# A change to a kernel

A Trainium2 kernel in raw Bass. Each change is traced through the code before it is run; then its result is given, and at the end why.

## The inputs

From the reference program:

~~~python
D_MODEL = 1024
BATCH = 1
SEQ = 512
DEPTH = 1
D_DN = 512
DN_HEADS = 4
DN_HEAD_DIM = 128
CONV_WIDTH = 4
CHUNK = 64
D_ATT = 512
ATT_HEADS = 8
ATT_HEAD_DIM = 64
DILATED_PATTERNS = ((128, 1), (512, 4), (2048, 16))
N_BUCKETS = 32
MAX_DISTANCE = 2048
D_MIX = D_DN + D_ATT
D_IN = 4 * D_DN + 2 * DN_HEADS + 4 * D_ATT
EPS = 1e-6
HEAD_DIM = 64
SWA_HEADS = 8
SWA_KV_HEADS = 2
SWA_GROUP = SWA_HEADS // SWA_KV_HEADS
WINDOW = 128
DIFF_HEADS = 4
DIFF_VDIM = 2 * HEAD_DIM
BLOCK = 128
D_FF = 2816
CONV_WIDTH_2 = 3
RMS_EPS = 1e-6
NEG_INF = -1e30
SWA_Q = SWA_HEADS * HEAD_DIM
SWA_KV = SWA_KV_HEADS * HEAD_DIM
DIFF_QK = DIFF_HEADS * 2 * HEAD_DIM
DIFF_V = DIFF_HEADS * DIFF_VDIM
IN_COLS = SWA_Q + 2 * SWA_KV + 2 * DIFF_QK + DIFF_V + 2 * D_MODEL
_drawn_inputs = setup_inputs
def setup_inputs(seed=0):
    out = dict(first_inputs(seed))
    for name, value in second_inputs(seed + 1).items():
        if name != "x":
            out[name + "_2"] = value
    return out
def setup_inputs(seed=0):
    import zlib
    import numpy as np
    out = dict(_drawn_inputs(seed))
    spreads = {}
    factors = {'q_norm_w': 8.0,
     'k_norm_w': 8.0,
     'norm1_g_2': 8.0,
     'swa_sinks_2': 159.012,
     'diff_lambda_2': 2.68,
     'diff_subln_g_2': 30.997,
     'norm2_g_2': 8.0,
     'conv_b_2': 24.741,
     'final_g_2': 22.953}
    for name, (base, spread) in spreads.items():
        noise = np.random.default_rng([zlib.crc32(name.encode()), seed]).standard_normal(out[name].shape)
        drawn = base * np.exp(spread * noise) if base else spread * noise
        out[name] = __import__('jax').numpy.asarray(drawn.astype(out[name].dtype))
    for name, factor in factors.items():
        out[name] = (out[name] * factor).astype(out[name].dtype)
    return out
~~~

## The kernel

This version passes the check below. Parts that the changes do not touch are left out, as marked.

~~~python
import math
from contextlib import ExitStack
import numpy as np
import concourse.bass as bass
from concourse import mybir
F32 = mybir.dt.float32
F32R = mybir.dt.float32r
ACT = mybir.ActivationFunctionType
ALU = mybir.AluOpType
P = 128
SEQ = 512
D = 1024
KT = D // P
TT = SEQ // P
D_DN, DN_H = 512, 4
ATT_H, HD = 8, 64
# ... lines 17 to 21 left out
BLK = 2048
# ... lines 23 to 31 left out
C_ID, C_ONE, C_INVD, C_INVH, C_BLK, C_TRIU, C_STRIU, C_NM0, C_NMT0, C_LVL = range(10)
# ... lines 33 to 71 left out
def build(nc, a, out, toep):
    with ExitStack() as ctx:
# ... lines 74 to 80 left out
        def sb(name, shape, dt=F32):
            return at(name, shape, dt)[0]
        top[0] = (nc.sbuf_base + 31) // 32 * 32
        raw = [sb(f"raw{s}", [P, BLK]) for s in range(2)]
        whi = [sb(f"whi{s}", [P, BLK], F32R) for s in range(2)]
        wlo = [sb(f"wlo{s}", [P, BLK], F32R) for s in range(2)]
        split_at = top[0]
        hh = sb("h_hi", [P, KT, SEQ], F32R)
        hl = sb("h_lo", [P, KT, SEQ], F32R)
# ... lines 90 to 96 left out
        def m(n):
            return mats[:, n, :]
# ... lines 99 to 103 left out
        qcol, kcol, nw1, dncol, subcol = sc[:, 24:25], sc[:, 25:26], sc[:, 26:34], sc[:, 34:35], sc[:, 35:36]
        g1c, g2c, gfc = sc[:, 36:44], sc[:, 44:52], sc[:, 52:60]
        csil = sc[:, 60:68]
        beta, gdec, gc, egc, tail, bege, glst = (sc[:, 80 + 16 * k:96 + 16 * k] for k in range(7))
# ... lines 108 to 113 left out
        def col(name, n=0):
            return colA[:, ROWS_A[name] + n:ROWS_A[name] + n + 1]
        top[0] = U
        qkv = sb("dn_qkv", [P, 12, SEQ])
        zs = sb("dn_z", [P, 4, SEQ])
        gate = sb("att_gate", [P, 4, SEQ])
        qk_att = sb("att_qk", [P, 8, SEQ])
# ... lines 121 to 126 left out
        cv = [sb(f"conv{s}", [P, SEQ]) for s in range(2)]
# ... lines 128 to 142 left out
        toe = [sb(f"toe{h}", [P, SEQ]) for h in range(ATT_H)]
# ... lines 144 to 149 left out
        ktail = sb("dn_ktail", [P, TT, DN_H, P])
        vb = sb("dn_vb", [P, TT, DN_H, P])
        attnT = sb("dn_attnT", [P, TT, DN_H, P])
        Dk = [sb(f"dn_D{s}", [P, DN_H, P]) for s in range(2)]
        state = sb("dn_state", [P, DN_H, P])
        ends.append(top[0])
        X = at("dn_X", [P, TT, DN_H, P], offset=split_at)[0]
        XT = at("dn_XT", [P, TT, DN_H, P], offset=split_at + 8192)[0]
# ... lines 158 to 167 stand in the diff
        top[0] = U
# ... lines 169 to 202 left out
        bank = [ctx.enter_context(nc.psum_tensor(f"bank{b}", [P, SEQ], F32)) for b in range(8)]
        def four(ap):
            return ap.rearrange("p (h i) -> p h i", h=4)
        def over(ap, n=P):
            return ap.rearrange("p (h o) -> p h o", o=1).to_broadcast([P, 4, n])
# ... lines 208 to 213 left out
        S = Signals()
        def before(tag, what):
            n = int(tag[1])
            if tag[0] == "n":
                return n if what == "rs" else KT * n - KT * (n > 0 and what == "aff")
            return (n - 1) * (4 if what in ("out", "hi", "lo") else 32)
        class Chain:
            def __init__(self, eng, name):
                self.eng, self.sem, self.n = eng, S[name], 0
            def __call__(self, ins):
                ins.then_inc(self.sem, 1)
# ... lines 225 to 232 left out
        w_up = a["w_up_2"][0].rearrange("(k p) c -> p k c", p=P)
# ... lines 234 to 250 stand in the diff
            return range(before // 8, after // 8)
        block = ctx.enter_context(nc.Block())
        @block.sync
        def _(sp):
            def weights(n, dsts, i=0):
                s, use = n % 2, n // 2 + i
                if n >= 2:
                    sp.wait_ge(S["hi_ready"], n - 1 + 2 * i)
                    sp.wait_ge(S["lo_ready"], n - 1 + 2 * i)
                for dst, src in dsts(raw[s]):
                    sp.dma_start(dst, src).then_inc(S[f"raw_full{s}"], 16)
            def cols(w, c, width=256):
                def dsts(r):
                    v = r[:, :].rearrange("p (k c) -> p k c", k=KT)
                    return [(v[:, 4 * h:4 * h + 4, 0:width], w[:, 4 * h:4 * h + 4, bass.ds(c, width)])
                            for h in range(2)]
                return dsts
            sp.dma_start(mats[:, C_ID, :], a["k_mats"][:, 0:P]).then_inc(S["x_in_ident"], 16)
# ... lines 269 to 275 stand in the diff
            for j in range(4):
                weights(N_S1 + j, cols(w_out, 256 * j))
# ... lines 278 to 313 left out
        def start_xt(pool, c):
# ... lines 315 to 317 left out
            pool.tensor_tensor(XT[:, c], XT[:, c], each(ident), ALU.add).then_inc(S["dn_xt0"], 1)
        @block.gpsimd
        def _(pool):
            pool.dma_start(relT[:, :], a["rel_bias"].rearrange("h b -> b h"), allow_slow_non_contiguous=True).then_inc(S["in_rel"], 16)
            pool.dma_start(onehot[:, :], a["k_onehot"]).then_inc(S["in_rel"], 16)
            pool.dma_start(logm[:, :], a["k_logm"].to_broadcast([ATT_H, SEQ + P])).then_inc(S["in_rel"], 16)
            pool.dma_start(rowsM[:, :], a["b_ada_2"].rearrange("o (j p) -> (o j) p", p=P)).then_inc(S["in_rowsM"], 16)
            def lo(n, i=0):
                s = n % 2
                pool.wait_ge(S["hi_ready"], n + 1 + 2 * i)
                pool.tensor_tensor(wlo[s][:, :], raw[s][:, :], whi[s][:, :].bitcast(F32), ALU.subtract)\
                    .then_inc(S["lo_ready"], 1)
            def ada_load(p):
                c, kt = divmod(p, KT)
                pool.dma_start(ada_w[p % 2][:, :], a["w_ada_2"][0, kt * P:(kt + 1) * P, c * D:(c + 1) * D])\
# ... lines 333 to 343 left out
            for n in range(S0_BLOCKS):
                lo(n + 1)
                if n == 3:
# ... lines 347 to 366 stand in the diff
                    pool.wait_ge(S["g_ready"], 1)
                    pool.wait_ge(S["in_masks"], 16)
                if c >= 2:
                    pool.wait_ge(S["dn_grow"], c - 1)
# ... lines 371 to 376 stand in the diff
            pool.wait_ge(S["att_out"], 4)
            pool.dma_start(abase[:, :], a["k_alibi"]).then_inc(S["in_alibi"], 16)
            for n in range(N_S1 + 2, N_S2 + 10):
                lo(n)
# ... lines 381 to 438 left out
        FILL = {dil_steps: (S0_BLOCKS, 25, 32), swa_steps: (N_S2 + 9, GATE_T, 32), diff_steps: (N_S2 + 9, GATE_T, 16)}
        def steps_before(steps, w):
            return steps(w - 1) if w or steps is diff_steps else 0
        def tiles_done(steps, w):
            _, T, units = FILL[steps]
# ... lines 444 to 451 left out
        def evac(eng, T, i=0):
            eng.wait_ge(S[f"evac{T % 4}"], T // 4 + 1 + i)
        @block.tensor
        def _(pe):
            def bank_free(T, i=0):
                if T >= 4:
                    pe.wait_ge(S[f"evac{T % 4}"], T // 4 + i)
            def three(ps, lo, wcol, h_hi, h_lo, start, stop):
# ... lines 460 to 462 left out
                return pe.matmul(ps, wl, h_hi, start=False, stop=stop)
            def gemm(n, T, us=(0, 1), acts=None, ks=KT, stride=256, first=0, ready=None, i=0):
                ah, al = acts or (hh, hl)
                pe.wait_ge(S["lo_ready"], n + 1 + 2 * i)
# ... lines 467 to 478 stand in the diff
                    bank_free(T + k, i)
                    for kt in range(ks):
                        mm = three(ring(T + k)[:, :], n % 2, kt * stride + u * P + first,
                                   ah[:, kt, :], al[:, kt, :], kt == 0, kt == ks - 1)
                    mm.then_inc(S["tile_ready"], 1)
            def norm_sum(tag, b, kt):
                pe.wait_ge(S["rms_sq"], before(tag, "sq") + kt + 1)
                pe.matmul(bank[b][:, :], m(C_INVD), (sq if tag == "n0" else nsq)[kt % 2][:, :],
                          start=kt == 0, stop=kt == KT - 1).then_inc(S["rms_sum"], 1)
# ... lines 488 to 525 left out
            for n in range(S0_BLOCKS):
                if n == 0:
# ... lines 528 to 534 stand in the diff
                        if k == 0:
                            pe.wait_ge(S["brow_ready"], 2)
                        if k >= 2:
# ... lines 538 to 545 stand in the diff
                    mm.then_inc(S["ba_tr"], 1)
# ... lines 547 to 558 left out
            pe.wait_ge(S["v_ready"], 4)
# ... lines 560 to 566 stand in the diff
                units = list(units)
# ... lines 568 to 570 left out
                def qk(g):
                    if g >= len(maps):
                        return
                    if g >= 2:
                        pe.wait_ge(S["att_s"], before(tag, "s") + g - 1)
# ... lines 576 to 578 left out
                def turn(w):
                    pe.wait_ge(S["att_p"], before(tag, "p") + w + 1)
                    if w >= 2:
                        pe.wait_ge(S["att_pT"], before(tag, "pT") + w - 1)
# ... lines 583 to 617 left out
            pe.wait_ge(S["in_masks"], 16)
# ... lines 619 to 625 stand in the diff
                    pe.wait_ge(S["dn_dtb"], c - 1)
                pe.matmul(bank[c % 2][:, :], m(C_ONE), P1[:, c % 2].rearrange("p h i -> p (h i)"), start=True, stop=True)\
# ... lines 628 to 633 stand in the diff
                if c >= 1:
                    pe.wait_ge(S["dn_at"], 2 * c)
                tok = slice(c * P, (c + 1) * P)
                for h in range(DN_H):
# ... lines 638 to 641 left out
                for b, f in ((4, 4), (7, 8)):
# ... lines 643 to 645 left out
                        pe.wait_ge(S["dn_x"], c)
# ... lines 647 to 652 stand in the diff
                    mm = pe.transpose(bank[7][:, h * P:(h + 1) * P], AT[:, c, h, :], ident)
# ... lines 654 to 678 left out
            for c in range(TT):
                pe.wait_ge(S["dn_upd"], 4 * (N_LVL - 1) + c + 1)
                if c >= 1:
                    pe.wait_ge(S["dn_u"], c)
                    pe.wait_ge(S["dn_w"], c)
                for h in range(DN_H):
                    pe.matmul(bank[6][:, h * P:(h + 1) * P], XT[:, c, h, :], vb[:, c, h, :], start=True, stop=True)
# ... lines 686 to 691 stand in the diff
                    pe.wait_ge(S["dn_s"], c)
# ... lines 693 to 702 stand in the diff
                    pe.wait_ge(S["dn_u"], 4)
                    pe.wait_ge(S["dn_w"], 4)
# ... lines 705 to 724 stand in the diff
            norm_sum("n1", 2, 6)
            norm_sum("n1", 2, 7)
            gemm(N_S2, T_S2, ready=(S["rms_lo"], before("n1", "lo") + 1))
# ... lines 728 to 806 left out
        def _(act):
            link = Chain(act, "act_chain")
# ... lines 809 to 830 left out
            act.dma_start(dtb, a["dt_bias"].to_broadcast([P, DN_H])).then_inc(S["in_small"], 16)
            act.dma_start(alog, a["a_log"].to_broadcast([P, DN_H])).then_inc(S["in_small"], 16)
# ... lines 833 to 837 left out
            def hi(n, i=0):
                s = n % 2
                act.wait_ge(S[f"raw_full{s}"], 32 * (n // 2 + 1) + 32 * i)
                slot_free(act, n, i)
                act.activation(whi[s][:, :], raw[s][:, :], ACT.Copy).then_inc(S["hi_ready"], 1)
            def squares(tag, kt, src, buf):
                if kt >= 2:
                    act.wait_ge(S["rms_sum"], before(tag, "sum") + kt - 1)
                act.activation(buf[kt % 2][:, :], src, ACT.Square).then_inc(S["rms_sq"], 1)
            def rsqrt(ps, y, yy, done):
                act.preload_act_table_set("natural_log_exp_and_others")
                link(act.activation(yy, ps, ACT.Ln, bias=eps))
                link(act.activation(y, yy, ACT.Exp, scale=-0.5))
                act.activation(yy, y, ACT.Square).then_inc(S[done], 1)
            act.wait_ge(S["scal_done"], 1)
            for kt in range(KT):
                act.wait_ge(S["xT_ready"], kt + 1)
                squares("n0", kt, xT[:, kt, :], sq)
# ... lines 856 to 861 stand in the diff
            act.wait_ge(S["scal_done"], 2)
# ... lines 863 to 869 stand in the diff
                    act.dma_start(toep, brow[:, :].rearrange("h (o x) -> h o x", o=1).to_broadcast([ATT_H, P, SEQ + P]))\
                        .then_inc(S["toep_out"], 16)
                ts = tiles_of(n)
# ... lines 873 to 887 stand in the diff
                    act.activation(sq[k % 2][:, :], src, ACT.Square).then_inc(S["sq_done"], 1)
                if n >= 1:
                    for k in norm_of(n - 1):
                        act.wait_ge(S["sum_done"], k + 1)
# ... lines 892 to 898 stand in the diff
                    act.activation(sl, sl, ACT.Ln, bias=1.0)
# ... lines 900 to 902 left out
            def attention(tag, units, tail):
# ... lines 904 to 907 left out
                def exps(w):
                    if w >= len(units):
                        return
                    for g in range(M * w, M * w + M):
                        n = maps[g]["k"].shape[-1]
                        stat = st[g % 4]
                        act.wait_ge(S["att_s"], before(tag, "s") + g + 1)
# ... lines 915 to 935 left out
            attention("a1", units_a1(), lambda w: gate_tiles(dil_steps, w))
# ... lines 937 to 939 left out
            for c in range(TT):
# ... lines 941 to 945 left out
                for h in range(DN_H):
                    ins = act.activation(Dk[c % 2][:, h, :], bank[c % 2][:, h * P:(h + 1) * P], ACT.Relu,
# ... lines 948 to 952 left out
                for h in range(DN_H):
                    ps = bank[4][:, h * P:(h + 1) * P]
                    act.activation(kbe[:, c, h, :], ps, ACT.Copy, scale=bege[:, 4 * c + h:4 * c + h + 1])
                    ins = act.activation(ktail[:, c, h, :], ps, ACT.Copy, scale=tail[:, 4 * c + h:4 * c + h + 1])
                ins.then_inc(S["dn_kv"], 1)
                act.wait_ge(S["dn_ktr"], 2 * c + 2)
                for h in range(DN_H):
                    ins = act.activation(vb[:, c, h, :], bank[7][:, h * P:(h + 1) * P], ACT.Copy,
                                         scale=beta[:, 4 * c + h:4 * c + h + 1])
                ins.then_inc(S["dn_kv"], 1)
            for T in range(29, 33):
                evac(act, T)
            act.activation(zs[:, :, :], zs[:, :, :], ACT.Silu).then_inc(S["gate_silu"], 1)
            act.activation(gate[:, :, :], gate[:, :, :], ACT.Silu).then_inc(S["gate_silu"], 1)
            act.preload_act_table_set("natural_log_exp_and_others")
# ... lines 968 to 1010 stand in the diff
                        act.wait_ge(S["tile_ready"], T + 1)
                        for k in range(2):
                            r = slice(64 * k, 64 * k + 64)
                            ins = act.activation(q_a2[r, t, :], ring(T)[r, :], ACT.Copy,
                                                 scale=HD ** -0.5 / SWA_SLOPES[2 * t + k])
                        ins.then_inc(S[f"evac{T % 4}"], 1)
                    elif j in (3, 4):
                        act.wait_ge(S["tile_ready"], T + 1)
                        act.activation(q_a3[:, t - 6, :], ring(T)[:, :], ACT.Copy,
                                       scale=HD ** -0.5 / DIFF_SLOPES[t - 6]).then_inc(S[f"evac{T % 4}"], 1)
# ... lines 1021 to 1043 left out
            for k in range(KT):
                act.activation(hh[:, k, :], branch_out(k), ACT.Copy).then_inc(S["att_hi"], 1)
            for j in range(4):
# ... lines 1047 to 1051 left out
                for q in (2 * j, 2 * j + 1):
                    act.wait_ge(S["merged_ready"], q + 1)
                    act.activation(mh[:, q, :], mS[q % 2][:, :], ACT.Copy).then_inc(S["mg_hi"], 1)
            for j in range(4):
                hi(N_S4 + j + 1)
# ... lines 1057 to 1073 stand in the diff
            hi(N_S6 + 10)
            for kt in range(KT):
                act.wait_ge(S["x3_ready"], kt + 1)
                squares("n3", kt, xT[:, kt, :], nsq)
            act.wait_ge(S["rms_sum"], before("n3", "sum") + KT)
            rsqrt(bank[0][:, :], nry[0][:, :], nry[1][:, :], "rms_rs")
            for t in range(TT):
                act.wait_ge(S["y_tr"], 2 * t + 1)
                act.activation(y_tok[:, t, 0:512], bank[(2 * t + 1) % 8][:, :], ACT.Copy).then_inc(S["y_out0"], 1)
        @block.vector
        def _(dve):
            link = Chain(dve, "dve_chain")
            def rest(dst, src, high, done):
                return dve.tensor_tensor(dst, src, high.bitcast(F32), ALU.subtract).then_inc(S[done], 1)
            def newton(ps, y, yy, done=None):
                ins = dve.scalar_tensor_tensor(yy, ps, eps, yy, op0=ALU.add, op1=ALU.mult)
                if done:
                    ins.then_inc(S[done[0]], 1)
                    dve.wait_ge(S[done[0]], done[1])
                else:
                    link(ins)
                link(dve.scalar_tensor_tensor(yy, yy, -3.0, y, op0=ALU.add, op1=ALU.mult))
# ... lines 1096 to 1112 left out
            def norm_h(tag, g, z, buf):
                for kt in range(KT + 1):
                    if 2 <= kt < KT:
                        dve.wait_ge(S["rms_lo"], before(tag, "lo") + kt - 1)
                    if kt < KT:
                        dve.scalar_tensor_tensor(buf[kt % 2][:, :], xT[:, kt, :], g[:, kt:kt + 1], z,
                                                 op0=ALU.mult, op1=ALU.mult).then_inc(S["rms_hf"], 1)
                    if kt >= 1:
                        dve.wait_ge(S["rms_hi"], before(tag, "hi") + kt)
                        rest(hl[:, kt - 1, :], buf[(kt - 1) % 2][:, :], hh[:, kt - 1, :], "rms_lo")
# ... lines 1123 to 1129 left out
            for k in range(2):
                ins = dve.tensor_tensor_reduce(out=lamrow[:, 128 * k:128 * k + 64], in0=lamrow[:, 128 * k:128 * k + 64],
# ... lines 1132 to 1139 left out
            def ada():
# ... lines 1141 to 1145 left out
                if kt == 0:
                    if c >= 2:
                        dve.wait_ge(S["ada_fold"], c - 1)
                    ins = dve.tensor_scalar(acc, ada_w[p % 2][:, :], csil[:, 0:1], None, ALU.mult)
                else:
                    dve.wait_ge(S["ada_piece"], p)
                    ins = dve.scalar_tensor_tensor(acc, ada_w[p % 2][:, :], csil[:, kt:kt + 1], acc, op0=ALU.mult, op1=ALU.add)
                ins.then_inc(S["ada_piece"], 1)
# ... lines 1154 to 1172 stand in the diff
                        dve.wait_ge(S["tile_ready"], T + 1)
                        dst = qk_att[:, T - 13, :] if n < 11 else v_att[:, T - 21, :]
                        dve.tensor_copy(dst, ps[:, :]).then_inc(S[f"evac{T % 4}"], 1)
                for _ in range(ADA_STEP.get(n, 0)):
                    ada()
                if n >= 1:
                    for k in norm_of(n - 1):
                        dve.wait_ge(S["rs_done"], k + 1)
                        newton(bank[2 + k % 2][:, :], ry[k % 2][:, :], ryy[k % 2][:, :], ("nt_done", k + 1))
                        if k < 8:
                            t, g = qkv[:, k, :], -0.5 * P ** -0.5 if k < 4 else -0.5
                        else:
# ... lines 1185 to 1191 stand in the diff
                    link(dve.tensor_tensor(x4(sa), ba_tok[:, :, 4:8],
                                           dtb.rearrange("p (o h) -> p o h", o=1).to_broadcast([P, TT, DN_H]), ALU.add))
# ... lines 1194 to 1200 stand in the diff
                                             ea.rearrange("p (o h) -> p o h", o=1).to_broadcast([P, TT, DN_H]),
# ... lines 1202 to 1205 left out
            def attention(tag, units, bias_wait, tail):
# ... lines 1207 to 1210 left out
                def scores(w):
                    if w >= len(units):
                        return
                    if w >= 2:
                        dve.wait_ge(S["att_p"], before(tag, "p") + w - 1)
                    for g in range(M * w, M * w + M):
# ... lines 1217 to 1224 left out
                        if mp["sink"] is None:
                            ins = dve.tensor_scalar(stat[:, 1:2], stat[:, 0:1], -mp["slope"], None, ALU.mult)
                        else:
                            ins = dve.tensor_scalar(stat[:, 1:2], stat[:, 0:1], mp["sink"], -mp["slope"], ALU.max, ALU.mult)
                        ins.then_inc(S["att_s"], 1)
                def probs(w):
                    n = units[w]["n"] * P
                    p = p_[w % 2][:, 0:n]
                    for k in range(M):
# ... lines 1234 to 1240 left out
                        if k == 0:
                            if w >= 2:
                                dve.wait_ge(S["att_t"], before(tag, "t") + w - 1)
                            ins = dve.tensor_scalar(p, s, stat[:, 3:4], None, ALU.mult)
# ... lines 1245 to 1276 left out
            for g, row, scale in ((g1c, ROWS_A["norm1_g"], 8), (g2c, ROWS_A["norm2_g"], 32)):
                link(dve.scalar_tensor_tensor(g, modc[:, scale:scale + 8], 1.0, colA[:, row:row + 8], op0=ALU.add, op1=ALU.mult))
                ins = dve.tensor_scalar(g, g, -0.5, None, ALU.mult)
# ... lines 1280 to 1285 left out
            for c in range(TT):
                four_c = slice(4 * c, 4 * c + 4)
                tok = slice(c * P, (c + 1) * P)
# ... lines 1289 to 1307 left out
                dve.tensor_tensor(X[:, c], X[:, c], each(ident), ALU.add).then_inc(S["dn_x"], 1)
            def masked(l, c):
                dve.wait_ge(S["dn_p1"], 4 * l + c + 1)
                dve.tensor_tensor(P1[:, c], four(bank[c % 2][:, :]), each(m(C_LVL + l)), ALU.mult).then_inc(S["dn_p1s"], 1)
            def update(l, c):
# ... lines 1313 to 1315 left out
                dve.tensor_tensor(XT[:, c], XT[:, c], four(bank[4 + c % 2][:, :]), ALU.subtract).then_inc(S["dn_upd"], 1)
# ... lines 1317 to 1322 left out
            for c in range(TT):
                dve.wait_ge(S["dn_uw"], c + 1)
# ... lines 1325 to 1359 stand in the diff
                    dve.wait_ge(S["tile_ready"], T + 1)
                    dve.tensor_tensor(xT[:, kt, :], xT[:, kt, :], ring(T)[:, :], ALU.add).then_inc(S[f"evac{T % 4}"], 1)
            dve.wait_ge(S["rms_rs"], before("n1", "rs") + 1)
# ... lines 1363 to 1365 left out
            for j in range(9):
                for T in (T_S2 + 2 * j, T_S2 + 2 * j + 1):
                    t = T - T_S2
                    ps = ring(T)
                    if j in (2, 5, 6, 7, 8):
                        dve.wait_ge(S["tile_ready"], T + 1)
                    if t == 4:
                        for g in range(2):
                            for half in range(2):
                                ins = dve.tensor_copy(k_a2[64 * half:64 * half + 64, g, :], ps[64 * g:64 * g + 64, :])
                        ins.then_inc(S[f"evac{T % 4}"], 1)
# ... lines 1377 to 1474 left out
    toep = nc.dram_tensor("bias_rows", (ATT_H, P, SEQ + P), F32, kind="Internal").ap()
# ... lines 1476 to 1478 left out
~~~

## The check

Each version is built for the chip and then run in the instruction-level simulator with its race detector on. The run must end, and the outputs must be finite and agree with the reference within bounds. A version can fail by a data race, a semaphore race, a deadlock, NaN or inf, wrong values, a read of memory that it has not written, or a refusal by the build. The simulator fills memory that was never written with NaN and refuses most reads of bytes that still belong to an earlier tile. The race detector takes semaphore waits and drains, with what follows from them, as order. Queue order serves between TensorE's matmuls and transposes, except in the row-tile case below; on another engine it does not order a compute instruction's write after an earlier compute instruction's read, whatever the distance. It also counts as data races, when nothing orders them, two engines on one PSUM bank and 32-partition quadrant, reads included; two matmuls from different row tiles of one tiling mode into one bank and quadrant; and two Pool instructions in which different Q7 cores both read or both write the same 16 partitions, the cores being counted from each operand's start partition. A wait on an engine's compute instruction covers its earlier compute instructions. Most reads of SBUF or PSUM bytes last written under another tensor's name are refused, padding included.

## Change 1, to the kernel above

~~~diff
--- before.py
+++ after.py
@@ -158,10 +158,10 @@
         AT = at("dn_AT", [P, TT, DN_H, P], offset=split_at + 24576)[0]
         P1 = at("dn_P1", [P, TT, DN_H, P], offset=split_at + 16384)[0]
         top[0] = V
+        mixf = [sb(f"mixf{s}", [P, SEQ]) for s in range(2)]
         s_a1 = [sb(f"s_a1{s}", [P, SEQ]) for s in range(2)]
         p_a1 = [sb(f"p_a1{s}", [P, SEQ]) for s in range(2)]
         pT_a1 = [sb(f"pT_a1{s}", [P, SEQ]) for s in range(2)]
-        mixf = [sb(f"mixf{s}", [P, SEQ]) for s in range(2)]
         nsq = [sb(f"nsq{s}", [P, SEQ]) for s in range(2)]
         nry = [sb(f"nry{s}", [P, SEQ]) for s in range(2)]
         nhf = [sb(f"nhf{s}", [P, SEQ]) for s in range(2)]
@@ -234,17 +234,17 @@
         w_dn = a["w_down_2"][0].rearrange("(k p) c -> p k c", p=P)
         N_S1, N_S2, N_S3, N_S4, N_S5, N_S6 = 17, 21, 38, 42, 46, 68
         T_S1, T_S2, T_S3, T_S4, T_S5 = 33, 41, 75, 91, 99
-        ADA_STEP = {1: 1, 2: 1, 3: 1, 4: 1, 5: 1, 6: 2} | {n: 4 for n in range(7, 13)}
+        ADA_STEP = {n: 1 for n in range(1, 7)} | {n: 3 for n in range(7, 12)}
         ADA_S0 = sum(ADA_STEP.values())
-        OFFS = [256 * n for n in range(6)] + [2048] + [2056 + 256 * n for n in range(6)] + [1536, 1792] \
+        OFFS = [2048] + [256 * n for n in range(6)] + [2056 + 256 * n for n in range(6)] + [1536, 1792] \
             + [2056 + 256 * n for n in (6, 7)]
         S0_BLOCKS = 13
         def norm_of(n):
-            if n < 4:
-                return [2 * n, 2 * n + 1]
+            if 1 <= n < 5:
+                return [2 * n - 2, 2 * n - 1]
             return [8 + 2 * (n - 7), 9 + 2 * (n - 7)] if 7 <= n < 11 else []
         def tiles_of(n):
-            return [2 * n, 2 * n + 1] if n < 6 else [12] if n == 6 else [13 + 2 * (n - 7), 14 + 2 * (n - 7)]
+            return [0] if n == 0 else [2 * n - 1, 2 * n] if n < 7 else [13 + 2 * (n - 7), 14 + 2 * (n - 7)]
         def fold_at(n):
             before = sum(v for k, v in ADA_STEP.items() if k < n - 1)
             after = sum(v for k, v in ADA_STEP.items() if k < n)
@@ -269,7 +269,7 @@
             for t in range(TT):
                 sp.dma_start(x_tok[:, t, :], a["x"][0, t * P:(t + 1) * P, :]).then_inc(S[f"x_in{t}"], 16)
             for n in range(17):
-                if n == 6:
+                if n == 0:
                     weights(n, cols(w_in, OFFS[n], P))
                 else:
                     weights(n, cols(w_in, OFFS[n]))
@@ -347,20 +347,20 @@
                     pool.wait_ge(S["toep_out"], 16)
                     pool.wait_ge(S["cols_ready"], 2)
                     pool.wait_ge(S["scal_done"], 2)
-                    for h in range(ATT_H):
-                        pool.dma_start(toe[h][:, :],
-                                       bass.AP(toep.tensor, h * P * (SEQ + P) + P - 1, [[SEQ + P - 1, P], [1, SEQ]]))\
-                            .then_inc(S[f"toe_in{h}"], 16)
-                for _ in range(ADA_STEP.get(n, 0)):
+                if 3 <= n < 3 + ATT_H:
+                    h = n - 3
+                    pool.dma_start(toe[h][:, :],
+                                   bass.AP(toep.tensor, h * P * (SEQ + P) + P - 1, [[SEQ + P - 1, P], [1, SEQ]]))\
+                        .then_inc(S[f"toe_in{h}"], 16)
+                for _ in range(ADA_STEP.get(n - 1, 0)):
                     ada_next()
             lo(S0_BLOCKS + 1)
             for w in range(8):
                 ada_next()
-            for b in range(4):
+            for b in range(3):
                 lo(S0_BLOCKS + 2 + b)
                 for w in range(8):
                     ada_next()
-            pool.wait_ge(S["mod_ready"], 1)
             pool.wait_ge(S["tile_ready"], T_S1)
             for c in range(TT):
                 if c == 0:
@@ -371,6 +371,8 @@
                     pool.wait_ge(S["dn_brow"], c - 1)
                 pool.tensor_tensor(P1[:, c % 2], over(gdec[:, 4 * c:4 * c + 4]), each(m(C_TRIU)), ALU.mult).then_inc(S["dn_gtri"], 1)
                 pool.tensor_tensor(P1[:, 2 + c % 2], over(beta[:, 4 * c:4 * c + 4]), each(ident), ALU.mult).then_inc(S["dn_gtri"], 1)
+                if c == 1:
+                    lo(N_S1 + 1)
                 if c >= 1:
                     start_xt(pool, c - 1)
             start_xt(pool, TT - 1)
@@ -467,12 +469,16 @@
                 if ready:
                     for k in range(len(us)):
                         bank_free(T + k, i)
-                    for kt in range(ks):
-                        pe.wait_ge(ready[0], ready[1] + kt)
+                    order = list(range(ks)) if isinstance(ready, tuple) else [4, 5, 6, 7, 0, 1, 2, 3]
+                    for kt in order:
+                        if isinstance(ready, tuple):
+                            pe.wait_ge(ready[0], ready[1] + kt)
+                        elif kt in ready:
+                            pe.wait_ge(*ready[kt])
                         for k, u in enumerate(us):
                             mm = three(ring(T + k)[:, :], n % 2, kt * stride + u * P + first,
-                                       ah[:, kt, :], al[:, kt, :], kt == 0, kt == ks - 1)
-                            if kt == ks - 1:
+                                       ah[:, kt, :], al[:, kt, :], kt == order[0], kt == order[-1])
+                            if kt == order[-1]:
                                 mm.then_inc(S["tile_ready"], 1)
                     return
                 for k, u in enumerate(us):
@@ -528,7 +534,7 @@
                     pe.wait_ge(S["rms_hf"], before("n0", "hf") + 1)
                     pe.wait_ge(S["xT_ready"], 8)
                     pe.wait_ge(S["cols_ready"], 2)
-                gemm(n, tiles_of(n)[0], (0,) if n == 6 else (0, 1), ready=(S["rms_lo"], before("n0", "lo") + 1) if n == 0 else None)
+                gemm(n, tiles_of(n)[0], (0,) if n == 0 else (0, 1), ready=(S["rms_lo"], before("n0", "lo") + 1) if n == 0 else None)
                 if n >= 1:
                     for k in norm_of(n - 1):
                         pe.wait_ge(S["sq_done"], k + 1)
@@ -538,8 +544,8 @@
                             pe.wait_ge(S["nt_done"], k - 1)
                         pe.matmul(bank[2 + k % 2][:, :], m(C_ONE if k < 8 else C_BLK), sq[k % 2][:, :],
                                   start=True, stop=True).then_inc(S["sum_done"], 1)
-                if n == 7:
-                    evac(pe, 12)
+                if n == 1:
+                    evac(pe, 0)
                     pe.wait_ge(S["brow_ready"], 2)
                     for t in range(TT):
                         mm = pe.transpose(bank[4][:, 8 * t:8 * t + 8], baT[:, t * P:(t + 1) * P], ident[0:8, 0:8])
@@ -560,7 +566,7 @@
             pe.wait_ge(S["norm_done"], 16)
             def dilated_fill(w):
                 gate_steps(dil_steps, w)
-                for c in range(3, 6):
+                for c in range(ADA_S0 // 8, 6):
                     if w == 8 * (c + 1) - ADA_S0 + 1:
                         fold(c)
             def attention(tag, units, tail=None):
@@ -619,7 +625,7 @@
             for T in range(29, 33):
                 evac(pe, T)
             pe.matmul(bank[5][:, 0:16], m(C_TRIU), gdec, start=True, stop=True).then_inc(S["dn_gct"], 1)
-            for c in range(TT):
+            def broadcasts(c):
                 pe.wait_ge(S["dn_gtri"], 2 * c + 2)
                 if c >= 2:
                     pe.wait_ge(S["dn_exp"], c - 1)
@@ -628,6 +634,8 @@
                     .then_inc(S["dn_grow"], 1)
                 pe.matmul(bank[2 + c % 2][:, :], m(C_ONE), P1[:, 2 + c % 2].rearrange("p h i -> p (h i)"),
                           start=True, stop=True).then_inc(S["dn_brow"], 1)
+            broadcasts(0)
+            for c in range(TT):
                 if c == 0:
                     pe.wait_ge(S["dn_egc"], 1)
                     pe.wait_ge(S["mod_ready"], 1)
@@ -647,6 +655,8 @@
                     for h in range(DN_H):
                         mm = pe.transpose(bank[b][:, h * P:(h + 1) * P], qkv[:, f + h, tok], ident)
                     mm.then_inc(S["dn_ktr"], 1)
+                if c + 1 < TT:
+                    broadcasts(c + 1)
                 pe.wait_ge(S["dn_at"], 2 * c + 1)
                 pe.wait_ge(S["dn_kv"], 2 * c + 2)
                 for h in range(DN_H):
@@ -686,6 +696,12 @@
                 for h in range(DN_H):
                     mm = pe.matmul(bank[7][:, h * P:(h + 1) * P], kbe[:, c, h, :], XT[:, c, h, :], start=True, stop=True)
                 mm.then_inc(S["dn_uw"], 1)
+            def out_sum(c):
+                pe.wait_ge(S["dn_osq"], c + 1)
+                if c >= 2:
+                    pe.wait_ge(S["dn_mix"], c - 1)
+                pe.matmul(bank[2 + c % 2][:, :], m(C_INVH), Dk[c % 2][:, :, :].rearrange("p h i -> p (h i)"),
+                          start=True, stop=True).then_inc(S["dn_osum"], 1)
             for c in range(TT):
                 tok = slice(c * P, (c + 1) * P)
                 if c >= 1:
@@ -693,10 +709,10 @@
                     for h in range(DN_H):
                         mm = pe.matmul(bank[0][:, h * P:(h + 1) * P], kbe[:, c, h, :], state[:, h, :], start=True, stop=True)
                     mm.then_inc(S["dn_ws"], 1)
-                pe.wait_ge(S["dn_vn"], c + 1)
+                pe.wait_ge(*((S["dn_vn"], c) if c else (S["dn_u"], 4)))
                 if c < TT - 1:
                     for h in range(DN_H):
-                        mm = pe.matmul(bank[1][:, h * P:(h + 1) * P], ktail[:, c, h, :], P1[:, c % 2, h, :], start=True, stop=True)
+                        mm = pe.matmul(bank[1][:, h * P:(h + 1) * P], ktail[:, c, h, :], vb[:, c, h, :], start=True, stop=True)
                     mm.then_inc(S["dn_su"], 1)
                 ob = (4, 5, 6, 7)[c]
                 if c == 0:
@@ -705,20 +721,14 @@
                 for h in range(DN_H):
                     if c >= 1:
                         pe.matmul(bank[ob][:, h * P:(h + 1) * P], state[:, h, :], qkv[:, h, tok], start=True, stop=False)
-                    mm = pe.matmul(bank[ob][:, h * P:(h + 1) * P], P1[:, c % 2, h, :], attnT[:, c, h, :],
+                    mm = pe.matmul(bank[ob][:, h * P:(h + 1) * P], vb[:, c, h, :], attnT[:, c, h, :],
                                    start=c == 0, stop=True)
                 mm.then_inc(S["dn_o"], 1)
-            for c in range(TT):
-                pe.wait_ge(S["dn_osq"], c + 1)
-                if c >= 2:
-                    pe.wait_ge(S["dn_mix"], c - 1)
-                pe.matmul(bank[2 + c % 2][:, :], m(C_INVH), Dk[c % 2][:, :, :].rearrange("p h i -> p (h i)"),
-                          start=True, stop=True).then_inc(S["dn_osum"], 1)
-            pe.wait_ge(S["dn_lo"], 4)
+                if c >= 1:
+                    out_sum(c - 1)
+            out_sum(TT - 1)
             for j in range(4):
-                if j == 0:
-                    pe.wait_ge(S["att_lo"], before("a1", "lo") + 4)
-                gemm(N_S1 + j, T_S1 + 2 * j)
+                gemm(N_S1 + j, T_S1 + 2 * j, ready=None if j else {4: (S["att_lo"], 4), 0: (S["dn_lo"], 4)})
                 for kt in (2 * j - 2, 2 * j - 1):
                     if kt >= 0:
                         norm_sum("n1", 2, kt)
@@ -856,6 +866,7 @@
             hi(0)
             act.wait_ge(S["rms_sum"], before("n0", "sum") + KT)
             rsqrt(bank[0][:, :], ry[0][:, :], ryy[0][:, :], "rms_rs")
+            hi(1)
             for kt in range(KT):
                 act.wait_ge(S["rms_hf"], before("n0", "hf") + kt + 1)
                 act.activation(hh[:, kt, :], h_f1[kt % 2][:, :], ACT.Copy).then_inc(S["rms_hi"], 1)
@@ -863,7 +874,6 @@
             act.activation(lams[:, 2:4], lams[:, 0:2], ACT.Exp).then_inc(S["lam_exp"], 1)
             act.wait_ge(S["cols_ready"], 1)
             act.activation(csil, colA[:, ROWS_A["c"]:ROWS_A["c"] + 8], ACT.Silu).then_inc(S["csil_ready"], 1)
-            hi(1)
             for n in range(S0_BLOCKS):
                 if n == 1:
                     act.wait_ge(S["brow_ready"], 2)
@@ -873,15 +883,15 @@
                 for T in ts:
                     if T == ts[-1]:
                         hi(n + 2)
-                    if n < 6:
+                    if 1 <= n < 7:
                         evac(act, T)
-                        act.activation(qkv[:, T, :], cv[T % 2][:, :], ACT.Silu).then_inc(S["silu_done"], 1)
+                        act.activation(qkv[:, T - 1, :], cv[T % 2][:, :], ACT.Silu).then_inc(S["silu_done"], 1)
                 for k, T in zip(norm_of(n), ts):
                     if k >= 2:
                         act.wait_ge(S["sum_done"], k - 1)
-                    if n < 6:
-                        act.wait_ge(S["silu_done"], T + 1)
-                        src = qkv[:, T, :]
+                    if n < 7:
+                        act.wait_ge(S["silu_done"], T)
+                        src = qkv[:, T - 1, :]
                     else:
                         evac(act, T)
                         src = qk_att[:, T - 13, :]
@@ -892,7 +902,7 @@
                         if k >= 2:
                             act.wait_ge(S["norm_done"], k - 1)
                         rsqrt(bank[2 + k % 2][:, :], ry[k % 2][:, :], ryy[k % 2][:, :], "rs_done")
-                if n == 9:
+                if n == 4:
                     act.wait_ge(S["ba_pre"], 1)
                     act.activation(ea, alog, ACT.Exp)
                     link(act.activation(sl, sb_, ACT.Exp, scale=-1.0))
@@ -968,43 +978,40 @@
             for c in range(TT):
                 act.wait_ge(S["dn_uw"], c + 1)
                 act.activation(kbe[:, c], four(bank[7][:, :]), ACT.Copy).then_inc(S["dn_w"], 1)
-            def osq1(c):
-                act.wait_ge(S["dn_o"], c + 1)
-                if c >= 2:
-                    act.wait_ge(S["dn_osum"], c - 1)
-                act.activation(Dk[c % 2][:, :, :], four(bank[4 + c][:, :]), ACT.Square).then_inc(S["dn_osq"], 1)
-            for p in range(4):
-                act.wait_ge(S["att_mix"], p + 1)
-                act.activation(hh[:, 4 + p, :], qk_att[:, p, :], ACT.Copy).then_inc(S["att_hi"], 1)
-            osq1(0)
-            osq1(1)
-            for c in range(TT):
-                act.wait_ge(S["dn_osum"], c + 1)
+            for c in range(TT + 1):
+                if c < TT:
+                    act.wait_ge(S["att_mix"], c + 1)
+                    act.activation(hh[:, 4 + c, :], qk_att[:, c, :], ACT.Copy).then_inc(S["att_hi"], 1)
+                    act.wait_ge(S["dn_o"], c + 1)
+                    if c >= 2:
+                        act.wait_ge(S["dn_osum"], c - 1)
+                    act.activation(Dk[c % 2][:, :, :], four(bank[4 + c][:, :]), ACT.Square).then_inc(S["dn_osq"], 1)
                 if c >= 1:
-                    act.wait_ge(S["dn_mix"], c)
-                rsqrt(four(bank[2 + c % 2][:, :]), ktail[:, 0], ktail[:, 1], "dn_ors")
-                if c + 2 < TT:
-                    osq1(c + 2)
-                act.wait_ge(S["dn_mix"], c + 1)
-                act.activation(hh[:, 0:4, c * P:(c + 1) * P], four(mixf[c % 2][:, :]), ACT.Copy).then_inc(S["dn_hi"], 1)
+                    e = c - 1
+                    act.wait_ge(S["dn_osum"], e + 1)
+                    rsqrt(four(bank[2 + e % 2][:, :]), ktail[:, 0], ktail[:, 1], "dn_ors")
+                    act.wait_ge(S["dn_mix"], e + 1)
+                    act.activation(hh[:, 0:4, e * P:(e + 1) * P], four(mixf[e % 2][:, :]), ACT.Copy).then_inc(S["dn_hi"], 1)
             for j in range(4):
                 if j >= 1:
                     hi(N_S1 + j + 1)
                 for kt in (2 * j, 2 * j + 1):
                     evac(act, T_S1 + kt)
                     squares("n1", kt, xT[:, kt, :], nsq)
-            def norm_h(tag, shift):
+            def norm_h(tag, shift, n):
                 act.wait_ge(S["rms_sum"], before(tag, "sum") + KT)
                 rsqrt(bank[2][:, :], nry[0][:, :], nry[1][:, :], "rms_rs")
+                hi(n)
                 for kt in range(KT):
                     act.wait_ge(S["rms_hf"], before(tag, "hf") + kt + 1)
                     act.activation(nhf[kt % 2][:, :], nhf[kt % 2][:, :], ACT.Identity,
                                    bias=modc[:, shift + kt:shift + kt + 1]).then_inc(S["rms_aff"], 1)
                     act.wait_ge(S["rms_aff"], before(tag, "aff") + kt + 1)
                     act.activation(hh[:, kt, :], nhf[kt % 2][:, :], ACT.Copy).then_inc(S["rms_hi"], 1)
-            norm_h("n1", 0)
+            norm_h("n1", 0, N_S2 + 1)
             for j in range(9):
-                hi(N_S2 + j + 1)
+                if j >= 1:
+                    hi(N_S2 + j + 1)
                 for T in (T_S2 + 2 * j, T_S2 + 2 * j + 1):
                     t = T - T_S2
                     if j < 2:
@@ -1057,17 +1064,16 @@
                 for kt in (2 * j, 2 * j + 1):
                     evac(act, T_S4 + kt)
                     squares("n2", kt, xT[:, kt, :], nsq)
-            norm_h("n2", 24)
+            norm_h("n2", 24, N_S5 + 1)
             with act.Fori(0, 11) as i:
                 for s in range(2):
-                    hi(N_S5 + s + 1, i)
                     T = T_S5 + 2 * s
                     evac(act, T, i)
                     act.activation(fg[s][:, :], fc[s][:, :], ACT.Gelu).then_inc(S["f_gelu"], 1)
+                    hi(N_S5 + s + 2, i)
                     evac(act, T + 1, i)
                     act.activation(fh[:, bass.ds(s + 2 * i, 1), :].rearrange("p k c -> p (k c)"), ff[s][:, :], ACT.Copy)\
                         .then_inc(S["f_hi"], 1)
-            hi(N_S6 + 1)
             with act.Fori(0, 4) as i:
                 for s in range(2):
                     hi(N_S6 + 2 + s, i)
@@ -1154,19 +1160,20 @@
             for n in range(S0_BLOCKS):
                 for T in tiles_of(n):
                     ps = ring(T)
-                    if n < 6:
+                    if 1 <= n < 7:
                         y = cv[T % 2]
                         dve.wait_ge(S["tile_ready"], T + 1)
-                        if T >= 2:
-                            dve.wait_ge(S["silu_done"], T - 1)
-                        link(dve.tensor_scalar(y[:, :], ps[:, :], col("conv_w", 36 + T), None, ALU.mult))
+                        q = T - 1
+                        if q >= 2:
+                            dve.wait_ge(S["silu_done"], q - 1)
+                        link(dve.tensor_scalar(y[:, :], ps[:, :], col("conv_w", 36 + q), None, ALU.mult))
                         for k in range(1, 4):
-                            ins = dve.scalar_tensor_tensor(y[:, k:], ps[:, 0:SEQ - k], col("conv_w", 12 * (3 - k) + T), y[:, k:],
+                            ins = dve.scalar_tensor_tensor(y[:, k:], ps[:, 0:SEQ - k], col("conv_w", 12 * (3 - k) + q), y[:, k:],
                                                            op0=ALU.mult, op1=ALU.add)
                             if k < 3:
                                 link(ins)
                         ins.then_inc(S[f"evac{T % 4}"], 1)
-                    elif n == 6:
+                    elif n == 0:
                         dve.wait_ge(S["tile_ready"], T + 1)
                         dve.tensor_copy(baT[:, :], ps[0:8, :]).then_inc(S[f"evac{T % 4}"], 1)
                     else:
@@ -1185,7 +1192,7 @@
                             t, g = qk_att[:, k - 8, :], qcol if k < 12 else kcol
                         dve.scalar_tensor_tensor(t, t, g, ryy[k % 2][:, :], op0=ALU.mult, op1=ALU.mult)\
                             .then_inc(S["norm_done"], 1)
-                if n == 8:
+                if n == 3:
                     dve.wait_ge(S["ba_tr"], 1)
                     link(dve.tensor_copy(ba_tok, bank[4][:, 0:32].rearrange("p (c e) -> p c e", c=TT)))
                     x4 = lambda ap: ap.rearrange("p (c h) -> p c h", c=TT)
@@ -1194,7 +1201,7 @@
                     dve.tensor_scalar(sr, sa, 0.0, None, ALU.max)
                     link(dve.tensor_scalar(sb_, sa, -1.0, None, ALU.mult))
                     dve.tensor_tensor(sb_, sb_, sa, ALU.max).then_inc(S["ba_pre"], 1)
-                if n == 10:
+                if n == 5:
                     dve.wait_ge(S["ba_act"], 1)
                     link(dve.tensor_tensor(sr, sr, sl, ALU.add))
                     dve.scalar_tensor_tensor(x4(gdec), x4(sr), -1.0,
@@ -1325,35 +1332,37 @@
                 dve.tensor_copy(vb[:, c], four(bank[6][:, :])).then_inc(S["dn_u"], 1)
             dve.wait_ge(S["dn_u"], 4)
             dve.wait_ge(S["gate_silu"], 2)
-            for c in range(TT):
-                if c == 0:
-                    dve.tensor_copy(P1[:, 0], vb[:, 0]).then_inc(S["dn_vn"], 1)
-                else:
-                    dve.wait_ge(S["dn_ws"], c)
-                    dve.tensor_tensor(P1[:, c % 2], vb[:, c], four(bank[0][:, :]), ALU.subtract).then_inc(S["dn_vn"], 1)
-                dve.tensor_tensor(qk_att[:, c, :], qk_att[:, c, :], gate[:, c, :], ALU.mult).then_inc(S["att_mix"], 1)
+            for c in range(TT + 1):
+                if c < TT:
+                    if c >= 1:
+                        dve.wait_ge(S["dn_ws"], c)
+                        dve.tensor_tensor(vb[:, c], vb[:, c], four(bank[0][:, :]), ALU.subtract).then_inc(S["dn_vn"], 1)
+                    dve.tensor_tensor(qk_att[:, c, :], qk_att[:, c, :], gate[:, c, :], ALU.mult).then_inc(S["att_mix"], 1)
                 if c < TT - 1:
                     dve.wait_ge(S["dn_su"], c + 1)
                     if c == 0:
                         dve.tensor_copy(state[:, :, :], four(bank[1][:, :])).then_inc(S["dn_s"], 1)
                     else:
                         dve.wait_ge(S["dn_o"], c + 1)
-                        link(dve.tensor_tensor(state[:, :, :], state[:, :, :], over(glst[:, 4 * c:4 * c + 4]), ALU.mult))
-                        dve.tensor_tensor(state[:, :, :], state[:, :, :], four(bank[1][:, :]), ALU.add).then_inc(S["dn_s"], 1)
+                        for h in range(DN_H):
+                            ins = dve.scalar_tensor_tensor(state[:, h, :], state[:, h, :], glst[:, 4 * c + h:4 * c + h + 1],
+                                                           bank[1][:, h * P:(h + 1) * P], op0=ALU.mult, op1=ALU.add)
+                        ins.then_inc(S["dn_s"], 1)
                     dve.wait_ge(S["dn_s"], c + 1)
-            for c in range(TT):
-                tok = slice(c * P, (c + 1) * P)
-                dve.wait_ge(S["att_hi"], c + 1)
-                rest(hl[:, 4 + c, :], qk_att[:, c, :], hh[:, 4 + c, :], "att_lo")
-                dve.wait_ge(S["dn_ors"], c + 1)
-                newton(four(bank[2 + c % 2][:, :]), ktail[:, 0], ktail[:, 1])
-                if c >= 2:
-                    dve.wait_ge(S["dn_hi"], c - 1)
-                mx4 = four(mixf[c % 2][:, :])
-                link(dve.scalar_tensor_tensor(mx4, four(bank[4 + c][:, :]), dncol, ktail[:, 1], op0=ALU.mult, op1=ALU.mult))
-                dve.tensor_tensor(mx4, mx4, zs[:, 0:4, tok], ALU.mult).then_inc(S["dn_mix"], 1)
-                dve.wait_ge(S["dn_hi"], c + 1)
-                rest(hl[:, 0:4, tok], mx4, hh[:, 0:4, tok], "dn_lo")
+                if c >= 1:
+                    e = c - 1
+                    tok = slice(e * P, (e + 1) * P)
+                    dve.wait_ge(S["att_hi"], e + 1)
+                    rest(hl[:, 4 + e, :], qk_att[:, e, :], hh[:, 4 + e, :], "att_lo")
+                    dve.wait_ge(S["dn_ors"], e + 1)
+                    newton(four(bank[2 + e % 2][:, :]), ktail[:, 0], ktail[:, 1])
+                    if e >= 2:
+                        dve.wait_ge(S["dn_hi"], e - 1)
+                    mx4 = four(mixf[e % 2][:, :])
+                    link(dve.scalar_tensor_tensor(mx4, four(bank[4 + e][:, :]), dncol, ktail[:, 1], op0=ALU.mult, op1=ALU.mult))
+                    dve.tensor_tensor(mx4, mx4, zs[:, 0:4, tok], ALU.mult).then_inc(S["dn_mix"], 1)
+                    dve.wait_ge(S["dn_hi"], e + 1)
+                    rest(hl[:, 0:4, tok], mx4, hh[:, 0:4, tok], "dn_lo")
             for j in range(4):
                 for kt in (2 * j, 2 * j + 1):
                     T = T_S1 + kt
~~~

### Trace

1. Hunks in order.
- H1: `mixf` moves to the start of region `V`; `s_a1`, `p_a1` and `pT_a1` shift up by 4 KiB.
- H2: `ADA_STEP`, `OFFS`, `norm_of`, `tiles_of`; the narrow block becomes n=0, tile 0.
- H3: SP loads the narrow weights at n=0.
- H4: Pool spreads the `toe` loads over n=3..10, uses `ADA_STEP.get(n - 1)` and `range(3)`, and loses the `mod_ready` wait.
- H5: `lo(N_S1 + 1)` at c==1.
- H6: `gemm` takes a dict `ready`, order 4..7, 0..3.
- H7/8: PE narrow gemm at n=0, `baT` transposes into bank 4 at n=1.
- H9: fold range.
- H10–12: `broadcasts(c+1)` is issued earlier (banks 0–3).
- H13–15: `out_sum` interleaved; `vb` replaces `P1`; `dn_vn` counts.
- H16–19: ACT `hi(1)` earlier, qkv index T−1, softplus at n=4.
- H20/21: ACT epilogue interleaved (`hh`, `Dk`, `ktail[:, 0:2]`, `mixf`); `hi` inside `norm_h` and the Fori.
- H22–25: DVE conv index q, gate steps at n=3 and n=5, epilogue interleaved.

2. Ada counts. New `ADA_S0` = 6 + 15 = 21; the old was 5 + 2 + 24 = 31. DVE runs `ada()` with steps at n=1..11. Pool runs the same 21 one iteration later, then 8 + 24 more calls, 53 against 48 pieces (6 × KT). The old total was 31 + 40 = 71, so surplus calls already existed; the body of `ada_next` is left out. `fold_at`: the sum over k<8 is 9 and over k<7 is 6, so fold 0 comes at n=8. The sums 18 and 15 give fold 1 at n=11. `range(21 // 8, 6)` covers c=2..5 at w = 4, 12, 20, 28, all below 32 units. All six folds occur.

3. Tiles. n=0 gives T=0, n=1 gives [1,2], n=6 gives [11,12], n=7 gives [13,14]: contiguous. DVE uses q = 0..11 for the conv columns and ACT writes `qkv[:, T-1]`. `silu_done` after tile T equals T. DVE's reuse of `cv[T % 2]` waits q−1 = T−2, the Silu of tile T−2. ACT's square waits `silu_done` T, its own tile. `norm_of(1)` = [0,1] pairs with T=1,2, i.e. qkv 0,1. With `norm_of(4)` = [6,7], heads 0..7 are normed as before.

4. Gate path. PE at n=1 waits `evac(pe, 0)`, met by DVE's `baT` copy. DVE copies bank 4 at n=3 behind `ba_tr`, ACT works at n=4 behind `ba_pre`, and DVE at n=5 behind `ba_act`. Does `ring(T)` use bank 4? Its definition is left out. `alog` and `dtb` are now read earlier; their waits on `in_small` are not printed. `hi(1)` before the `rms_hi` copies needs `raw_full1` from SP, which has no wait for n<2.

5. `lo`/`hi` counts. Old Pool: lo(14), lo(15..18). New: lo(14..17), then lo(18) at c==1, then the loop from `N_S1 + 2` = 19. The increment order is unchanged. lo(18) needs `hi_ready` 19, from ACT lines that are left out. `hi(N_S2 + 1)` moves into `norm_h("n1")`. In the Fori, `hi(N_S5 + s + 2, i)` covers blocks 48+2i and 49+2i, up to 69 = `N_S6 + 1`. With `hi(47)` in `norm_h("n2")` the sequence has no gap.

6. Removed `pool.wait_ge(S["mod_ready"], 1)`. Pool then writes `P1`, which aliases `hl` (`split_at + 16384`). `tile_ready` ≥ 33 orders these writes after every PE read of `hl` in the first gemms. Other uses of those bytes are in left-out lines.

7. `broadcasts(c+1)`. For c+1=2 it waits `dn_gtri` 6, `dn_exp` 1 and `dn_dtb` 1. Pool's c=2 needs `dn_grow` 1 and `dn_brow` 1 from broadcasts(0), and `start_xt(0)`, whose waits are left out. If those waits depend on chunk 0's last transpose, that transpose precedes broadcasts(2) on PE. No cycle shows.

8. `vb` in place. DVE overwrites `vb[:, c]` after `dn_ws` c, a PE signal issued after the earlier PE reads of `vb`. PE at c=0 waits `dn_u` 4; at c≥1 it waits `dn_vn` c, whose counts are now 1..3. The next write of bank 0 waits `dn_s` c, raised by DVE after its bank-0 read. The `state` update waits `dn_su` and `dn_o` c+1. These close.

9. `ktail[:, 0]`, `ktail[:, 1]` as rsqrt scratch now run inside the recurrence. Does ACT overwrite them before PE's state matmuls read them? At e=0, ACT waits `dn_osum` 1. PE issues `out_sum(0)` in trip c=1, after the bank-1 matmuls that read `ktail[:, 1]`, so the wait covers them. Trip c=2 reads `ktail[:, 2]`, which is disjoint. The dropped `dn_mix` c wait is replaced by the previous trip's `dn_mix` e+1.

10. Cycle test, e=0. ACT trip c=1 needs `att_mix` 2, which DVE raises after `dn_ws` 1, and `dn_o` 2, which PE raises after `dn_vn` 1. Then comes `dn_osum` 1, which needs `dn_osq` 1. DVE c=1 waits `dn_su` 2 and `dn_o` 2, then `att_hi` 1, `dn_ors` 1, raises `dn_mix` 1, and waits `dn_hi` 1. All are reachable. PE `out_sum(2)` waits `dn_mix` 1, and `out_sum(3)` waits `dn_mix` 2. The last trip ends. Bank 4+e is read by ACT's Square before `dn_ors`, then by DVE; banks 2/3 are ordered likewise.

11. The early writes into `hh`/`hl`. With [P, 8, 512] fp32, each k-tile is 2048 bytes. `X` occupies 0–8191 = `hh[:, 0:4]`, `XT` 8192–16383 = `hh[:, 4:8]`, `P1` 16384–24575 = `hl[:, 0:4]`, and `AT` 24576+ = `hl[:, 4:8]`.
- ACT's `hh[:, 4 + c]` follows `dn_uw` 4, which covers PE's last `XT` reads; `att_mix` covers DVE's updates.
- `hl[:, 0:4, tok]` is now written during the recurrence. The recurrence no longer reads `P1`, since `vb` replaced it.
- `X` and `AT` have their last PE readers before `dn_uw`.
No overlap is live.

12. `mixf` at `V`. DVE now writes it while `vb`, `kbe`, `ktail`, `attnT`, `state` and `zs` are live. What overlaps `V` is left out. `mixf` takes the former bytes of `s_a1`, itself last used in attention a1. ACT's `gate_silu` follows that use, and DVE waits for it. The shifted a1 buffers stay within the same total. `mixf` is written before it is read under its own name.

13. Dict gemm. kt=4 waits `att_lo` 4, and kt=0 waits `dn_lo` 4; both counts are reached, since `before("a1","lo")` = 0. `start` falls on kt 4 and `stop` on kt 3, per ring bank. `bank_free` comes first. If ring banks include 2–7, `bank_free` waits only on `evac`, and the kt=4 matmuls could write a bank before DVE finishes e=3. `att_lo` 4 is raised at the start of DVE's e=3, before `newton` reads bank 3 and the `mx4` op reads bank 7, so the question is which banks `ring(33)` and `ring(34)` name.

14. The printed code bounds the ring. During stage 0, banks 2/3 hold norm sums and bank 4 holds the transposes, and `evac{T % 4}` implies four ring banks among 0, 1, 5, 6, 7. T=33 and T=34 are slots 1 and 2. Only bank 7 (e=3) is still unread after `att_lo` 4: banks 0, 1, 5 and 6 have their ACT and DVE reads before it. A race arises only if slot 1 or slot 2 is bank 7; `ring` is left out.

15. Weighing. Counts, indices and cycles close on the printed lines. The riskiest new access is the kt=4 matmul of gemm 17, guarded by `att_lo` 4, which covers every candidate bank except 7. Unseen lines decide that case, the dropped `mod_ready` wait and the layout of `V`. No printed fault is certain, so the forecast is a pass, with a data race as the next most likely outcome.

Verdict before the run: it passes the check (chance of passing: 57 in 100).

### Result

The version read memory that it had not written, or went out of bounds.

~~~text
RuntimeError: Attempt to read data for sbuf tensor raw0_49 (id: 6) accessed memory that's partially uninitialized
~~~

## Trying a fix

The message names a read of `raw0`, tensor id 6, with part of it never written. `weights` fills `raw[n % 2]`, so block 0 is the first user of `raw0`. Change 1 moved the narrow block there: `cols(w_in, OFFS[n], P)` writes `v[:, 4 * h:4 * h + 4, 0:width]`, columns 0 to 127 of 256 in each of eight k-tiles, 1024 of 2048 elements. `hi(0)` then reads `raw[s][:, :]` whole, and Pool's subtraction for block 0 does too. At n=6 the other half still held block 4. A repair must write every element of `raw0` before `hi(0)`. Loading the full width does so; narrowing the splits would touch both engines and leave holes in `whi0` and `wlo0`. No other printed w_in load is narrow.

~~~diff
--- before.py
+++ after.py
@@ -270,8 +270,5 @@
                 sp.dma_start(x_tok[:, t, :], a["x"][0, t * P:(t + 1) * P, :]).then_inc(S[f"x_in{t}"], 16)
             for n in range(17):
-                if n == 0:
-                    weights(n, cols(w_in, OFFS[n], P))
-                else:
-                    weights(n, cols(w_in, OFFS[n]))
+                weights(n, cols(w_in, OFFS[n]))
             for j in range(4):
                 weights(N_S1 + j, cols(w_out, 256 * j))
~~~

Columns 2048 to 2303 lie inside the 4104 columns of D_IN, and the two DMAs still raise `raw_full0` by 32, so no count moves. PE still multiplies only u=0 of block 0, so the extra columns reach no result. No space is added. The remaining risk is a fault hidden so far: left-out aliases around `mixf`, the dropped `mod_ready` wait, and the bank that the reordered gemm writes while DVE finishes its last chunk. Chance of passing: 66 in 100.

The patched version passed the check.

The run confirms that filling `raw0` at block 0 cures the refused read; the patched version was not run on a chip. It gives up the narrow load: 128 more columns per k-tile are fetched and never multiplied. "A repair must write every element of `raw0` before `hi(0)`" is false: limiting both engines' block-0 accesses to the loaded columns would also serve. No other printed place needs mending.

## Why change 1 failed

The rule comes from the check: in most reads, every byte of the operand must have been written, even where its result is never used. Before the change, the full-width blocks 0, 2 and 4 had filled `raw[0]` ahead of the narrow block 6.

By the printed code only the checker objects: the copy and the subtract are elementwise, and block 0's gemm uses `us=(0,)`, the loaded columns if `three`, whose slices are left out, takes P of them. The failing version was not run on a chip.

The trace in hindsight. No step traced how much of `raw[0]` the load writes. Step 1 recorded "H3: SP loads the narrow weights at n=0" and never returned to it. Step 4 looked at `raw` only for waits: "`hi(1)` before the `rms_hi` copies needs `raw_full1` from SP". The trace took for granted that a load fills its `raw` buffer; comparing `0:width` in `cols` with `raw[s][:, :]` in `hi` and `lo` would have shown otherwise.

Step 5's counts hold: "`hi(N_S2 + 1)` moves into `norm_h("n1")`" leaves no gap. Step 14's "`evac{T % 4}` implies four ring banks among 0, 1, 5, 6, 7" was a guess about the unprinted `ring`. The bank-7 race suspected in steps 13 to 15 concerns lines that the patched version keeps unchanged, and it passed the check with them. Step 15's "No printed fault is certain" was false: the lines of `cols`, `weights` and `hi` that show this fault are all printed, so the forecast of a pass was wrong on printed code, not on unseen lines.

To carry over. When a partial-width load is moved to another position in a rotating buffer's sequence, check whether it becomes the first write of that buffer, and compare the columns it writes with the extent that each consumer reads.
